# A change to a kernel

A Trainium2 kernel in Tile. Each change is traced through the code before it is run; then its result is given, and at the end why.

## The inputs

From the reference program:

~~~python
D_MODEL = 1024
BATCH = 1
SEQ = 256
DEPTH = 2
N_META = 16
D_MIX = 2 * D_MODEL
W_GRP = D_MIX // 4
CONV_K = 4
D_FF = ((8 * D_MODEL // 3 + 127) // 128) * 128
EPS = 1e-6
CHUNK = 64
LEAD_PAD = CHUNK - N_META
LRU_HEAD_DIM = 64
LRU_HEADS = W_GRP // LRU_HEAD_DIM
LRU_C = 8.0
GDN_HEAD_DIM = 128
GDN_HEADS = W_GRP // GDN_HEAD_DIM
SSD_HEAD_DIM = 64
SSD_HEADS = W_GRP // SSD_HEAD_DIM
SSD_GROUPS = 2
SSD_STATE = 128
S5_GROUP_CH = 16
S5_GROUPS = W_GRP // S5_GROUP_CH
S5_STATE = 64
IN_SPLITS = (W_GRP, W_GRP, 3 * W_GRP, W_GRP, GDN_HEADS, GDN_HEADS,
             W_GRP, W_GRP + 2 * SSD_GROUPS * SSD_STATE, SSD_HEADS, W_GRP)
D_IN = sum(IN_SPLITS)
kernel_name = "hymba_style_parallel_hybrid_trunk"
F32 = jnp.float32
_first_inputs = setup_inputs
_narrow_inputs = setup_inputs
~~~

The reference program's inputs, by name, type and shape:

~~~text
x: float32 [1, 256, 1024]
meta_tokens: float32 [16, 1024]
ffn1_norm: float32 [2, 1024]
ffn1_w_gate: float32 [2, 1024, 2816]
ffn1_w_up: float32 [2, 1024, 2816]
ffn1_w_down: float32 [2, 2816, 1024]
mix_norm: float32 [2, 1024]
w_in: float32 [2, 1024, 5136]
w_out: float32 [2, 2048, 1024]
lru_conv_w: float32 [2, 4, 512]
lru_conv_b: float32 [2, 512]
lru_w_a: float32 [2, 8, 64, 64]
lru_b_a: float32 [2, 512]
lru_w_i: float32 [2, 8, 64, 64]
lru_b_i: float32 [2, 512]
lru_lambda: float32 [2, 512]
lru_norm: float32 [2, 512]
gdn_conv_w: float32 [2, 4, 1536]
gdn_a_log: float32 [2, 4]
gdn_dt_bias: float32 [2, 4]
gdn_norm: float32 [2, 128]
ssd_conv_w: float32 [2, 4, 1024]
ssd_conv_b: float32 [2, 1024]
ssd_a_log: float32 [2, 8]
ssd_dt_bias: float32 [2, 8]
ssd_d: float32 [2, 8]
ssd_norm: float32 [2, 512]
s5_a_re: float32 [2, 32, 64]
s5_a_im: float32 [2, 32, 64]
s5_log_dt: float32 [2, 32]
s5_b_re: float32 [2, 32, 64, 16]
s5_b_im: float32 [2, 32, 64, 16]
s5_c_re: float32 [2, 32, 16, 64]
s5_c_im: float32 [2, 32, 16, 64]
s5_d: float32 [2, 512]
s5_w_glu: float32 [2, 512, 512]
s5_norm: float32 [2, 512]
ffn2_norm: float32 [2, 1024]
ffn2_w_gate: float32 [2, 1024, 2816]
ffn2_w_up: float32 [2, 1024, 2816]
ffn2_w_down: float32 [2, 2816, 1024]
final_norm: float32 [1024]
~~~

## The kernel

This version passes the check below. Parts that the changes do not touch are left out, as marked.

~~~python
import re
import numpy as np
from contextlib import ExitStack
import concourse.bass as bass
import concourse.tile as tile
from concourse import mybir
F32 = mybir.dt.float32
F32R = mybir.dt.float32r
I32 = mybir.dt.int32
AF = mybir.ActivationFunctionType
ALU = mybir.AluOpType
AX = mybir.AxisListType.X
P = 128
T = 272
L = 2
FF = 22
EPS = 1e-6
BLK = ((0, 128), (128, 128), (256, 16))
NQ = 16
NC4 = 68
COLW = (('n1', 8), ('nm', 8), ('n2', 8), ('lconv', 16), ('lcb', 4), ('lba', 4), ('lbi', 4), ('llam', 4),
        ('lnorm', 4), ('gconv', 48), ('gnorm', 1), ('sconv', 32), ('scb', 8), ('snorm', 4), ('sd', 4),
        ('d5', 4), ('n5', 4), ('dtb', 12), ('alog', 12), ('fin', 8))
COLS = {}
NS = 0
# ... lines 26 to 28 left out
IN = dict(ax=(0, 512), ag=(512, 1024), q=(1024, 1536), k=(1536, 2048), v=(2048, 2560), bz=(2560, 3072),
          beta=(3072, 3076), alpha=(3076, 3080), cz=(3080, 3592), cx=(3592, 4104), cB=(4104, 4360),
          cC=(4360, 4616), dt=(4616, 4624), du=(4624, 5136))
IN_ORDER = ('du', 'k', 'q', 'v', 'cB', 'cC', 'cx', 'bz', 'ax', 'ag', 'cz')
OUT = dict(oB=4, oA=0, oC=8, oD=12)
RAWS, AHEAD, SPLITS = 3, 3, 4
RBUFS = 1
NF, KS = 4, 5
REGION = {'rq': 1088, 'rk': 1088, 'rv': 1088, 'ra': 1728, 'rn': 1728, 'rs': 1632, 'rz': 1632, 'r0': 1088, 'r1': 1088,
          'du': 1088, 'dU': 1088, 'dp': 1088, 'cx': 1088, 'dc': 1088, 'dz': 1088, 'rx': 1536, 'rg': 1952}
AT = {
    'q2': ('rq', 'mix', 0), 'k2': ('rk', 'mix', 0), 'v2': ('rv', 'mix', 0), 'at': ('ra', 'mix', 0), 'nt': ('rn', 'mix', 0),
    'vs': ('rs', 'mix', 0), 'z': ('rz', 'mix', 0), 'zb': ('dz', 'mix', 0),
    'D0': ('r0', 'mix', 0), 'E0': ('r0', 'mix', 512), 'no0': ('r1', 'mix', 0), 'f0': ('r1', 'mix', 512),
    'ft0': ('rq', 'mix', 0), 'f20': ('r1', 'mix', 0), 'f2t0': ('rq', 'mix', 512), 'f4t0': ('r0', 'mix', 0),
    'D1': ('rk', 'mix', 0), 'E1': ('rk', 'mix', 512), 'no1': ('rz', 'mix', 0), 'f1': ('rz', 'mix', 512),
    'ft1': ('rv', 'mix', 0), 'f21': ('rz', 'mix', 1024), 'f2t1': ('rv', 'mix', 512), 'f4t1': ('rk', 'mix', 0),
    'cx': ('cx', 'mix', 0), 'cB': ('dc', 'mix', 0), 'cC': ('dc', 'mix', 544),
    'xdt': ('rx', 'mix', 0), 'cg': ('rg', 'mix', 0), 'cy': ('rg', 'mix', 864),
    'uph': ('du', 'mix', 0), 'U4': ('dU', 'mix', 0), 'yph': ('dp', 'mix', 0), 'dy': ('dp', 'mix', 0), 'X0': ('dz', 'mix', 0), 'X1': ('dz', 'mix', 276),
    'dyh': ('dU', 'out', 0), 'dyl': ('du', 'out', 0), 'ag': ('dp', 'mix', 0), 'dacc': ('rx', 'mix', 0),
    'Bst0': ('du', 'mix', 0), 'Bst1': ('dU', 'mix', 0), 'Wst0': ('rx', 'mix', 0), 'Wst1': ('rg', 'mix', 0), 'bc': ('rg', 'mix', 1280),
    'Brep': ('dc', 'mix', 0), 'pt0': ('dp', 'mix', 0), 'pt1': ('cx', 'mix', 0),
}
OUT_AT = {4: ('rq', 0, 'rk', 0), 8: ('dc', 0, 'dc', 544), 10: ('cx', 0, 'cx', 544), 12: ('dU', 0, 'du', 0)}
ACT_AT = [(r, i * T) for r in ('rq', 'rk', 'rv', 'ra', 'rn', 'rs', 'rz', 'r0', 'r1') for i in range(REGION[r] // T)]
A3 = {'lx': 0, 'x16': 256, 'x16t': 512, 'xt': 768, 'dc': 1024, 'dtc16': 1216}
STEPS_TEXT = '''
du0 du1 du2 du3 k0 k1 sm k2 di0 k3 tk ks0 ks1 q0 do0 q1 di1 ks2 ks3 q2 R0 do1 q3 qs0 qs1 v0 di2 qs2 qs3 v1 bn be0 do2 v2
R1 bg0 di3 v3 be1 R2 bg1 cB0 be2 R3 do3 bg2 cB1 be3 da0 da1 bg3 bb cC0 da2 da3 bv0 bv1 bv2 cC1 ds0 ds1 ds2 ds3 cx0 cx1
dg0 cx2 dg1 cx3 cz0 dn0 cz1 dn1 bm0 cg0 cg1 cz2 bf00 bf01 bm1 cz3 bf02 bf03 ax0 xd0 xd1 xd2 ax1 bf04 am0 bf10 bf11 ax2
am1 bs00 bs01 bf12 bf13 ax3 am2 bs02 bf14 ag0 am3 ac bs03 S0 ag1 bs04 bs10 ag2 S1 bs11 bs12 ag3 as0 as1 bz0 bs13 ce0 S2
bs14 as2 bz1 as3 bt0 S3 bz2 bt1 ce1 an0 bz3 cp0 bo00 bo10 an1 bo20 bo30 ce2 bo01 bo11 bo21 bo31 ce3 oD0 cp1 bo02 bo12
bo22 bo32 S4 oA0 cn00 S5 oB0 cn01 ce4 S6 ce5 cp2 S7 ce6 ce7 cp3 cn10 cn11 oC0 oD1 oA1 oB1 oC1
'''
STEPS = [(re.match('[a-zA-Z]+', t)[0], tuple(int(d) for d in re.sub('[a-zA-Z]', '', t))) for t in STEPS_TEXT.split()]
def weights(ap):
    first = dict(zip(IN_ORDER, np.cumsum([0] + [(IN[n][1] - IN[n][0]) // P for n in IN_ORDER])))
    src = []
    for l in range(L):
        for j in range(2):
            src += [ap['wgu'][l, j, i] for i in range(2 * FF)] + [ap['wdn'][l, j, i] for i in range(FF)]
            if j == 0:
                for name, a in STEPS:
                    if name in IN:
                        src.append(ap['win'][l, int(first[name]) + a[0]])
                    elif name in OUT:
                        src += [ap['wout'][l, a[0] * 8 + list(OUT).index(name) * 2 + i] for i in range(2)]
                    elif name == 'sm':
                        src.append(ap['w16'][l])
                    elif name == 'dg':
                        src.append(ap['wglu'][l, a[0]])
    return src
class Trunk:
    def __init__(s, tc, ctx, ap):
        s.nc, s.tc, s.ctx, s.ap = tc.nc, tc, ctx, ap
        def pool(name, bufs, space=None):
            kw = {'space': space} if space else {}
            return ctx.enter_context(tc.tile_pool(name=name, bufs=bufs, **kw))
        s.wp = pool('wp', 4)
        s.cp = pool('cp', 1)
        s.rp = pool('rp', 2)
# ... lines 91 to 94 left out
        s.src = weights(ap)
        s.loaded, s.split, s.taken = [], [], 0
# ... lines 97 to 99 left out
    def nm(s, b):
        s.n += 1
        return f'{b}{s.n}'
    def const(s, shape, name, dt=F32):
        return s.cp.tile(shape, dt, name=name, tag=name)
    def rot(s, shape, tag, bufs=2, dt=F32):
        return s.rp.tile(shape, dt, name=s.nm(tag), tag=tag, bufs=bufs)
    def tmp(s):
        return s.rot([P, T], 'r', 9)
    def reg(s, region, era, o, n, dt=F32):
        now = s.now.get(region)
        if now is None or now[0] != era:
            t = s.cp.tile([P, REGION[region]], dt, name=s.nm(region), tag=region)
            now = s.now[region] = (era, t)
        return now[1][:, o:o + n]
    def buf(s, name, shape, dt=F32):
        n = 1
        for d in shape[1:]:
            n *= d
        if name in A3:
            v = s.a3[0:shape[0], A3[name]:A3[name] + n]
        else:
            r, era, o = AT[name]
            v = s.reg(r, era, o, n, dt)[0:shape[0]]
        if len(shape) == 3:
            v = v.rearrange('p (a b) -> p a b', a=shape[1])
        elif len(shape) == 4:
            v = v.rearrange('p (a b c) -> p a b c', a=shape[1], b=shape[2])
        elif len(shape) == 5:
            v = v.rearrange('p (a b c d) -> p a b c d', a=shape[1], b=shape[2], c=shape[3])
        return v
    def yk(s, k):
        if k < 4:
            return tuple(t[:, k * T:k * T + T] for t in s.ya)
        k0 = max(j for j in OUT_AT if j <= k)
        a, oa, b, ob = OUT_AT[k0]
        o = (k - k0) * T
        return s.reg(a, 'out', oa + o, T, F32R), s.reg(b, 'out', ob + o, T, F32R)
    def act(s, i):
        r, o = ACT_AT[i]
        return s.reg(r, 'act', o, T, F32R)
    def gps(s):
        return s.pg.tile([P, 512], F32, name=s.nm('g'), tag='g')
    def mps(s):
        return s.pm.tile([P, 512], F32, name=s.nm('m'), tag='m')
    def chunk(s):
        nc = s.nc
        n = s.taken
        s.taken += 1
        while len(s.split) < min(n + 1 + AHEAD, len(s.src)):
            i = len(s.split)
            while len(s.loaded) < min(i + RAWS, len(s.src)):
                src = s.src[len(s.loaded)]
                raw = s.wp.tile([P, 1024], F32, name=s.nm('raw'), tag='raw', bufs=RAWS)
                nc.sync.dma_start(out=raw[:, 0:src.shape[-1]], in_=src)
                s.loaded.append(raw)
            w = s.src[i].shape[-1]
            raw, hi, lo = s.loaded[i], *(s.wp.tile([P, 1024], F32R, name=s.nm(t), tag=t, bufs=SPLITS) for t in ('hi', 'lo'))
            nc.scalar.activation(out=hi[:, 0:w], in_=raw[:, 0:w], func=AF.Copy)
            nc.vector.tensor_tensor(out=lo[:, 0:w], in0=raw[:, 0:w], in1=hi[:, 0:w].bitcast(F32), op=ALU.subtract)
            s.split.append((hi, lo))
        return s.split[n]
    def mm3(s, ps, w, i, xh, xl, start, stop):
        nc = s.nc
        hi, lo = (t[:, i * P:(i + 1) * P] for t in w)
        nc.tensor.matmul(ps, lhsT=hi, rhs=xh, start=start, stop=False)
        nc.tensor.matmul(ps, lhsT=hi, rhs=xl, start=False, stop=False)
        nc.tensor.matmul(ps, lhsT=lo, rhs=xh, start=False, stop=stop)
    def token_sums(s, ps, acc, n, c=0, st=1):
        for b, o in enumerate(range(0, n, P)):
            w = min(P, n - o)
            s.nc.tensor.matmul(ps[0:w, c + b * st:c + b * st + 1], lhsT=acc[:, o:o + w], rhs=s.ones[:, 0:1], start=True, stop=True)
    def rstd_tok(s, ps, n, dim, eps, c=0, st=1):
        nc = s.nc
        tok, rs = s.rot([P, 4], 'tok'), s.rot([P, 4], 'toks', 8)
        nb = (n + P - 1) // P
        for b0, b1, w in ((0, n // P, P), (n // P, nb, n % P)):
            if w and b1 > b0:
                sums = ps[0:w, c + b0 * st:c + (b1 - 1) * st + 1:st]
                if isinstance(eps, float):
                    nc.vector.tensor_scalar(out=tok[0:w, b0:b1], in0=sums, scalar1=1.0 / dim, scalar2=eps, op0=ALU.mult, op1=ALU.add)
                else:
                    nc.vector.scalar_tensor_tensor(out=tok[0:w, b0:b1], in0=sums, scalar=1.0 / dim, in1=eps[0:w, b0:b1], op0=ALU.mult, op1=ALU.add)
                nc.gpsimd.tensor_tensor(out=rs[0:w, b0:b1], in0=tok[0:w, b0:b1], in1=s.mhalf[0:w, 0:1].to_broadcast([w, b1 - b0]), op=ALU.pow)
        return rs
    def rstd_bc(s, rs, n):
        pb = s.mps()
        for b, o in enumerate(range(0, n, P)):
            w = min(P, n - o)
            s.nc.tensor.matmul(pb[:, o:o + w], lhsT=rs[0:w, b:b + 1].to_broadcast([w, P]), rhs=s.ident[0:w, 0:w], start=True, stop=True)
        return pb[:, 0:n]
    def norm_tok(s, acc, n, dim, eps):
        ps = s.mps()
        s.token_sums(ps, acc, n)
        return s.rstd_tok(ps, n, dim, eps)
    def sumsq(s, acc, y, first):
        nc = s.nc
        if first:
            nc.gpsimd.tensor_tensor(out=acc, in0=y, in1=y, op=ALU.mult)
        else:
            n = y.shape[-1]
            t = s.tmp()[:, 0:n]
            nc.gpsimd.tensor_tensor(out=t, in0=y, in1=y, op=ALU.mult)
            nc.gpsimd.tensor_tensor(out=acc, in0=acc, in1=t, op=ALU.add)
    def col(s, name, l):
        o, n = COLS[name]
        return s.sm[:, l, o:o + n]
    def consts(s):
        nc = s.nc
        s.sm = s.const([P, L, NS], 'small')
# ... lines 210 to 219 left out
    def norm_in(s, k, g, sl):
        nc = s.nc
        h = s.h[:, k, sl]
        nc.scalar.activation(out=s.xh[:, k, sl], in_=h, func=AF.Copy, scale=g[:, k:k + 1])
        nc.vector.scalar_tensor_tensor(out=s.xl[:, k, sl], in0=h, scalar=g[:, k:k + 1], in1=s.xh[:, k, sl].bitcast(F32), op0=ALU.mult, op1=ALU.subtract)
        s.sumsq(s.acc[:, sl], h, k == 0)
    def norm_x(s, g, sl, rs):
        nc = s.nc
        n = sl.stop - sl.start
        nc.scalar.activation(out=s.rstd[:, sl], in_=s.rstd_bc(rs, n), func=AF.Copy)
        for k in range(8):
            t = s.tmp()[:, 0:n]
            nc.vector.scalar_tensor_tensor(out=t, in0=s.h[:, k, sl], scalar=g[:, k:k + 1], in1=s.rstd[:, sl], op0=ALU.mult, op1=ALU.mult)
            nc.scalar.activation(out=s.xh[:, k, sl], in_=t, func=AF.Copy)
            nc.vector.tensor_tensor(out=s.xl[:, k, sl], in0=t, in1=s.xh[:, k, sl].bitcast(F32), op=ALU.subtract)
    def tiles(s, count, sl, k0, k1, w, pss):
        n = sl.stop - sl.start
        for k in range(k0, k1):
            for c in range(count):
                s.mm3(pss[c][:, 0:n], w[c], k, s.xh[:, k, sl], s.xl[:, k, sl], k == 0, k == 7)
    def one_tile(s, sl):
        w, ps = s.chunk(), s.gps()
        s.tiles(1, sl, 0, 8, [w], [ps])
        return ps
    def first_tiles(s, g, sl):
        n = sl.stop - sl.start
        w = [s.chunk() for _ in range(NF)]
        pss = [s.gps() for _ in range(NF)]
        s.tiles(NF, sl, 0, KS, w, pss)
        rs = s.norm_tok(s.acc[:, sl], n, 1024, EPS)
        s.tiles(NF, sl, KS, 8, w, pss)
        s.norm_x(g, sl, rs)
        return pss
    def ffn(s, l, gain, sl, done, hooks={}):
        nc = s.nc
        n = sl.stop - sl.start
        r = s.rstd[:, sl]
        t0 = slice(0, n)
        def scaled(ps):
            t = s.tmp()[:, t0]
            nc.vector.tensor_tensor(out=t, in0=ps[:, t0], in1=r, op=ALU.mult)
            return t
        def evac(f, g, u):
            si, a = (s.tmp()[:, t0] for _ in range(2))
            nc.scalar.activation(out=si, in_=g[:, t0], func=AF.Silu)
            nc.vector.tensor_tensor(out=a, in0=si, in1=u[:, t0], op=ALU.mult)
            ah, al = s.act(f)[:, t0], s.act(FF + f)[:, t0]
            nc.scalar.activation(out=ah, in_=a, func=AF.Copy)
            nc.vector.tensor_tensor(out=al, in0=a, in1=ah.bitcast(F32), op=ALU.subtract)
        pss = s.first_tiles(gain, sl)
        for f in range(FF):
            g, u = (scaled(pss[i]) if i < NF else s.one_tile(sl) for i in (2 * f, 2 * f + 1))
            evac(f, g, u)
            for k in hooks.get(f, ()):
                k()
        w = None
        for m in range(8):
            ps = s.gps()
            for k in range(FF):
                i = (m * FF + k) % 8
                if i == 0:
                    w = s.chunk()
                s.mm3(ps[:, t0], w, i, s.act(k)[:, t0], s.act(FF + k)[:, t0], k == 0, k == FF - 1)
            nc.vector.scalar_tensor_tensor(out=s.h[:, m, sl], in0=ps[:, t0], scalar=0.5, in1=s.h[:, m, sl], op0=ALU.mult, op1=ALU.add)
            done(m)
    def mix_consts(s):
        nc = s.nc
        s.ident, s.mle, s.bpos, s.boff = (s.const([P, w], n) for n, w in (('ident', P), ('mle', T), ('bpos', P), ('boff', P)))
        u = s.tmp()[:, 0:P]
        for t, o in ((s.ident, 0), (s.mle, 128), (u, 400), (s.bpos, 528), (s.boff, 656)):
            nc.sync.dma_start(out=t, in_=s.ap['cst'][:, o:o + t.shape[1]])
        s.ugt = s.const([P, P], 'ugt', F32R)
        nc.vector.tensor_copy(out=s.ugt, in_=u)
        s.onesr = s.const([P, P], 'onesr', F32R)
        nc.vector.tensor_copy(out=s.onesr, in_=s.ones[:, 0:1].to_broadcast([P, P]))
        s.nM = 0
        s.half = s.const([P, 1], 'half')
        nc.gpsimd.memset(s.half, 0.5)
        s.tk = s.const([P, 3, 16], 'tk')
        nc.gpsimd.memset(s.tk, 0.0)
        s.nrm = s.const([P, 3, 8], 'nrm')
        nc.gpsimd.memset(s.nrm, 1.0)
        s.tokv = s.const([P, 3, 60], 'tokv')
        s.ghr = s.const([P, 3, 12], 'ghr', F32R)
        s.gnh = s.const([P, L], 'gnh')
        nc.vector.tensor_scalar(out=s.gnh, in0=s.sm[:, :, COLS['gnorm'][0]], scalar1=0.5, scalar2=None, op0=ALU.mult)
        s.nlog = s.const([P, L, 12], 'nlog')
        o = COLS['alog'][0]
        e = s.acc_exp(s.sm[:, :, o:o + 12], [P, L, 12])
        nc.vector.tensor_scalar(out=s.nlog, in0=e, scalar1=-1.0, scalar2=None, op0=ALU.mult)
    def tiny(s, shape, tag, dt=F32):
        n = 1
        for d in shape[1:]:
            n *= d
        o = 36 * s.places.setdefault(tag, len(s.places))
        v = s.a3[0:shape[0], o:o + n]
        if dt != F32:
            v = v.bitcast(dt)
        if len(shape) == 3:
            v = v.rearrange('p (a b) -> p a b', a=shape[1])
        return v
    def acc_exp(s, x, shape):
        v = s.nc.vector
        xc, n, r, p = (s.tiny(shape, t) for t in ('x', 'n', 'r', 'p'))
# ... lines 324 to 337 left out
    def softplus(s, x, shape):
        v = s.nc.vector
        a = s.tiny(shape, 'a')
        v.scalar_tensor_tensor(out=a, in0=x, scalar=-1.0, in1=x, op0=ALU.mult, op1=ALU.min)
        u = s.acc_exp(a, shape)
        d, q, q2, p = (s.tiny(shape, t) for t in ('d', 'q', 'q2', 'p'))
# ... lines 344 to 352 left out
        v.tensor_scalar(out=m, in0=x, scalar1=0.0, scalar2=None, op0=ALU.max)
        o = s.tiny(shape, 'o')
        v.scalar_tensor_tensor(out=o, in0=p, scalar=2.0, in1=m, op0=ALU.mult, op1=ALU.add)
        return o
    def tokens(s, ps):
        nc = s.nc
        sm = s.tmp()[0:16, :]
        nc.scalar.activation(out=sm, in_=ps[0:16, 0:T], func=AF.Copy)
        return sm
    def token_scalars(s, sm, l):
        nc = s.nc
        pt = s.mps()
        for b, (o, w) in enumerate(BLK):
            nc.tensor.transpose(pt[0:w, b * 16:b * 16 + 16], sm[:, o:o + w], s.ident[0:16, 0:16])
        nc.vector.tensor_copy(out=s.tk[:, 0:2, :], in_=pt[:, 0:32].rearrange('p (b c) -> p b c', b=2))
        nc.vector.tensor_copy(out=s.tk[0:16, 2, :], in_=pt[0:16, 32:48])
        x = s.tiny([P, 3, 12], 'tx')
        nc.vector.tensor_tensor(out=x, in0=s.tk[:, :, 4:16], in1=s.col('dtb', l).unsqueeze(1).to_broadcast([P, 3, 12]), op=ALU.add)
        sp = s.softplus(x, [P, 3, 12])
        s.g = s.tokv[:, :, 0:12]
        nc.vector.tensor_tensor(out=s.g, in0=sp, in1=s.nlog[:, l, :].unsqueeze(1).to_broadcast([P, 3, 12]), op=ALU.mult)
        s.dtc = s.tokv[:, :, 24:32]
        nc.vector.tensor_scalar(out=s.dtc, in0=sp[:, :, 4:12], scalar1=0.25, scalar2=None, op0=ALU.mult)
        s.gh = s.ghr
        nc.vector.tensor_copy(out=s.gh, in_=s.g)
        s.gl = s.tokv[:, :, 12:24]
        nc.vector.tensor_tensor(out=s.gl, in0=s.g, in1=s.gh.bitcast(F32), op=ALU.subtract)
        t = s.tiny([P, 3, 4], 'tb')
        nc.scalar.activation(out=t, in_=s.tk[:, :, 0:4], func=AF.Tanh, scale=0.5)
        s.beta = s.tokv[:, :, 32:36]
        nc.vector.tensor_scalar(out=s.beta, in0=t, scalar1=0.5, scalar2=0.5, op0=ALU.mult, op1=ALU.add)
    def decay_in(s, hh):
        nc = s.nc
        r = [s.rot([P, 432], 'R' + x, RBUFS, F32R) for x in 'hl']
        for t, g in zip(r, (s.gh.bitcast(F32), s.gl)):
            nc.gpsimd.tensor_scalar(out=t[:, 0:272], in0=s.mle, scalar1=g[:, 0, hh:hh + 1], scalar2=1.0, op0=ALU.mult, op1=ALU.mult)
            nc.gpsimd.tensor_scalar(out=t[:, 272:416], in0=s.mle[:, 0:144], scalar1=g[:, 1, hh:hh + 1], scalar2=1.0, op0=ALU.mult, op1=ALU.mult)
            nc.gpsimd.tensor_scalar(out=t[0:16, 416:432], in0=s.mle[0:16, 0:16], scalar1=g[0:16, 2, hh:hh + 1], scalar2=1.0, op0=ALU.mult, op1=ALU.mult)
        return r
    def decay(s, r):
        nc = s.nc
        ps = s.mps()
# ... lines 395 to 407 left out
    def causal(s, e):
        for a, w in ((0, 128), (272, 128), (416, 16)):
            s.nc.gpsimd.affine_select(out=e[0:w, a:a + w], in_=e[0:w, a:a + w], pattern=[[1, w]], compare_op=ALU.is_ge, fill=0.0, base=0, channel_multiplier=-1)
    def conv(s, ps, dst, taps, bias=None):
        nc = s.nc
        if bias is None:
            nc.scalar.activation(out=dst, in_=ps[:, 0:T], func=AF.Copy, scale=taps[:, 3:4])
        else:
            nc.scalar.activation(out=dst, in_=ps[:, 0:T], func=AF.Identity, scale=taps[:, 3:4], bias=bias)
        t = s.tmp()
        nc.scalar.activation(out=t[:, 1:T], in_=ps[:, 0:T - 1], func=AF.Copy, scale=taps[:, 2:3])
        for j in range(2):
            o = 3 - j
            nc.vector.scalar_tensor_tensor(out=dst[:, o:T], in0=ps[:, 0:T - o], scalar=taps[:, j:j + 1], in1=dst[:, o:T], op0=ALU.mult, op1=ALU.add)
        nc.gpsimd.tensor_tensor(out=dst[:, 1:T], in0=dst[:, 1:T], in1=t[:, 1:T], op=ALU.add)
    def silu2(s, x, dst):
        nc = s.nc
        t = s.tmp()
        nc.scalar.activation(out=t, in_=x, func=AF.Tanh, scale=0.5)
        nc.vector.scalar_tensor_tensor(out=dst, in0=t, scalar=1.0, in1=x, op0=ALU.add, op1=ALU.mult)
    def conv_silu(s, ps, dst, taps, bias=None):
        c = s.tmp()
        s.conv(ps, c, taps, bias)
        s.silu2(c, dst)
    def ysplit(s, y, k):
        nc = s.nc
        hi, lo = s.yk(k)
        nc.scalar.activation(out=hi, in_=y, func=AF.Copy)
        nc.vector.tensor_tensor(out=lo, in0=y, in1=hi.bitcast(F32), op=ALU.subtract)
    def b_unit(s, ps, kind, i, l):
        ft = {'q': 0, 'k': 4, 'v': 8}[kind] + i
        c = s.col('gconv', l)[:, ft * 4:ft * 4 + 4]
        if i == 0:
            s.__dict__[kind + '2'] = s.buf(kind + '2', [P, 4, T])
            if kind == 'k':
                s.psn = s.mps()
        dst = s.__dict__[kind + '2'][:, i, :]
        s.conv_silu(ps, dst, c)
    def b_sums(s, kind, i):
        t = s.tmp()
        x = s.__dict__[kind + '2'][:, i, :]
        s.nc.gpsimd.tensor_tensor(out=t, in0=x, in1=x, op=ALU.mult)
        s.token_sums(s.psn, t, T, i + (4 if kind == 'q' else 0), 8)
# ... lines 451 to 461 left out
        s.epq = s.tokv[:, :, 44:48]
        nc.vector.tensor_scalar(out=s.epq, in0=s.nrm[:, :, 4:8], scalar1=4 * 128 * EPS, scalar2=None, op0=ALU.mult)
    def b_decay(s, h):
        s.be[h] = s.decay(s.R[h])
        s.causal(s.be[h])
# ... lines 467 to 473 left out
        for src, is_q in ((k, 0), (q, 1)):
# ... lines 475 to 484 left out
    def b_values(s, b):
        nc = s.nc
        if b == 0:
            s.vs = s.buf('vs', [P, 3, 4, 128])
        o, w = BLK[b]
        ps = s.mps()
        for h in range(4):
            nc.tensor.transpose(ps[0:w, h * 128:h * 128 + 128], s.v2[:, h, o:o + w], s.ident)
        for h in range(4):
            nc.scalar.activation(out=s.vs[0:w, b, h], in_=ps[0:w, h * 128:h * 128 + 128], func=AF.Copy, scale=s.rki[0:w, b, h:h + 1])
    def b_blocks(s):
        nc = s.nc
        scr = s.dp.tile([1, 68 * 2064], F32, name=s.nm('scr'), tag='scr')
        s2 = s.dp.tile([2, 68 * 256], F32, name=s.nm('s2'), tag='s2')
# ... lines 499 to 514 left out
        for j, (src, dst) in enumerate(((x, dc), (xt, dtc))):
# ... lines 516 to 523 left out
    def mm4(s, lhs, rhs):
        ps = s.mps()
        for h in range(4):
            s.nc.tensor.matmul(ps[:, h * 128:h * 128 + 128], lhsT=lhs(h), rhs=rhs(h), start=True, stop=True)
        return ps
    def b_masks(s, b):
        nc = s.nc
        g = lambda n: s.buf(f'{n}{b}', [P, 4, 128])
        m = s.bm[b] = {n: g(n) for n in ('D', 'E', 'no', 'f', 'ft', 'f2', 'f2t', 'f4t')}
        a = (0, 272)[b]
        mask = s.bpos.rearrange('p (b t) -> p b t', t=16).unsqueeze(1).to_broadcast([P, 4, 8, 16])
        for eng, dst, src in ((nc.vector, m['D'], s.dc), (nc.gpsimd, m['E'], s.dtc16)):
            eng.tensor_tensor(out=dst.rearrange('p h (b t) -> p h b t', t=16), in0=src[:, b].unsqueeze(2).to_broadcast([P, 4, 8, 16]), in1=mask, op=ALU.mult)
        nc.gpsimd.tensor_tensor(out=m['no'], in0=s.nt[:, :, a:a + 128], in1=s.boff.unsqueeze(1).to_broadcast([P, 4, 128]), op=ALU.mult)
    def b_factor(s, b, j):
        nc = s.nc
        dst, a, c = (('f', 'no', 'D'), ('ft', 'D', 'no'), ('f2', 'ft', 'f'), ('f2t', 'f', 'ft'), ('f4t', 'f2', 'f2t'))[j]
        m = s.bm[b]
        ps = s.mm4(lambda h: m[a][:, h, :], lambda h: m[c][:, h, :])
        flat = m[dst].rearrange('p h c -> p (h c)')
        if j % 2 == 0:
            nc.scalar.activation(out=flat, in_=ps, func=AF.Copy)
        else:
            nc.vector.tensor_copy(out=flat, in_=ps)
# ... lines 548 to 567 left out
    def b_tail(s, j):
        nc = s.nc
        ps = s.mps()
        x = s.vs[0:16, 2]
        p4 = ps[0:16, :].rearrange('p (h d) -> p h d', h=4)
        if j == 0:
# ... lines 574 to 582 left out
    def b_out(s, h, l, j):
        nc = s.nc
        y = s.zb[:, h, :]
        if j == 0:
            ps = s.mps()
            nc.tensor.matmul(ps[:, 0:272], lhsT=s.vs[:, 0, h, :], rhs=s.at[:, h, 0:272], start=True, stop=False)
            nc.tensor.matmul(ps[:, 128:272], lhsT=s.vs[:, 1, h, :], rhs=s.at[:, h, 272:416], start=False, stop=False)
            nc.tensor.matmul(ps[:, 256:272], lhsT=s.vs[0:16, 2, h, :], rhs=s.at[0:16, h, 416:432], start=False, stop=True)
            t = s.bt[h] = s.tmp()
            nc.scalar.activation(out=t, in_=ps[:, 0:T], func=AF.Square)
            nc.vector.scalar_tensor_tensor(out=y, in0=ps[:, 0:T], scalar=s.gnh[:, l:l + 1], in1=y, op0=ALU.mult, op1=ALU.mult)
        elif j == 1:
            pn = s.mps()
            s.token_sums(pn, s.bt[h], T)
            s.bt[h] = s.rstd_tok(pn, T, 128, s.epq[:, :, h])
        else:
            pb = s.rstd_bc(s.bt[h], T)
            o = s.tmp()
            nc.vector.tensor_tensor(out=o, in0=y, in1=pb, op=ALU.mult)
            s.ysplit(o, 4 + h)
    def c_unit(s, ps, kind, i, l):
        ft = {'x': 0, 'B': 4, 'C': 6}[kind] + i
        if i == 0:
            s.__dict__['c' + kind] = s.buf('c' + kind, [P, 4 if kind == 'x' else 2, T])
        s.conv_silu(ps, s.__dict__['c' + kind][:, i, :], s.col('sconv', l)[:, ft * 4:ft * 4 + 4], s.col('scb', l)[:, ft:ft + 1])
    def c_xdt(s, b):
        nc = s.nc
        if b == 0:
            s.xdt = s.buf('xdt', [P, 3, 8, 64])
        o, w = BLK[b]
        ps = s.mps()
        for i in range(4):
            nc.tensor.transpose(ps[0:w, i * 128:i * 128 + 128], s.cx[:, i, o:o + w], s.ident)
        nc.vector.tensor_tensor(out=s.xdt[0:w, b], in0=ps[0:w, :].rearrange('p (h d) -> p h d', h=8), in1=s.dtc[0:w, b, :].unsqueeze(2).to_broadcast([w, 8, 64]), op=ALU.mult)
    def c_gram(s, g):
        nc = s.nc
        if g == 0:
            s.cg = s.buf('cg', [P, 2, 432])
        B, C = s.cB[:, g, :], s.cC[:, g, :]
        ps = s.mps()
# ... lines 623 to 629 left out
    def c_decay(s, h):
        e = s.ce[h] = s.decay(s.R[4 + h])
        gt = s.cg[:, h // 4, :]
        s.nc.vector.tensor_tensor(out=e[:, 0:416], in0=gt[:, 0:416], in1=e[:, 0:416], op=ALU.mult)
        s.nc.vector.tensor_tensor(out=e[0:16, 416:432], in0=gt[0:16, 416:432], in1=e[0:16, 416:432], op=ALU.mult)
    def c_pair(s, i, l):
        nc = s.nc
        ps = s.mps()
# ... lines 638 to 650 left out
    def c_norm(s, g, l, j):
        if j == 0:
            s.cacc[g] = s.norm_tok(s.cacc[g], T, 256, 16 * EPS)
        else:
            pb = s.rstd_bc(s.cacc[g], T)
            for k in (2 * g, 2 * g + 1):
                o = s.tmp()
                s.nc.vector.scalar_tensor_tensor(out=o, in0=s.cy[:, k, :], scalar=s.col('snorm', l)[:, k:k + 1], in1=pb, op0=ALU.mult, op1=ALU.mult)
                s.ysplit(o, 8 + k)
    def a_consts(s):
        nc = s.nc
        c = COLS
        cut = lambda n: s.sm[:, :, c[n][0]:c[n][0] + c[n][1]]
        m = s.tiny([P, 2, 4], 'lm')
        nc.vector.tensor_scalar(out=m, in0=cut('llam'), scalar1=-1.0, scalar2=None, op0=ALU.mult)
        sp = s.softplus(m, [P, 2, 4])
        s.sp2 = s.const([P, 2, 4], 'sp2')
        nc.vector.tensor_scalar(out=s.sp2, in0=sp, scalar1=2.0, scalar2=None, op0=ALU.mult)
        s.hb = s.const([P, 2, 8], 'hb')
        o = c['lba'][0]
        nc.vector.tensor_scalar(out=s.hb, in0=s.sm[:, :, o:o + 8], scalar1=0.5, scalar2=None, op0=ALU.mult)
    def gelu2(s, x, dst):
        nc = s.nc
        q, t = s.tmp(), s.tmp()
        nc.scalar.activation(out=q, in_=x, func=AF.Square)
        nc.vector.scalar_tensor_tensor(out=q, in0=q, scalar=1.0 / 0.044715, in1=x, op0=ALU.add, op1=ALU.mult)
        nc.scalar.activation(out=t, in_=q, func=AF.Tanh, scale=0.7978845608028654 * 0.044715)
        nc.vector.scalar_tensor_tensor(out=dst, in0=t, scalar=1.0, in1=x, op0=ALU.add, op1=ALU.mult)
    def a_unit(s, ps, i, l):
        nc = s.nc
        if i == 0:
            t = [s.rot([P, w], n, 1) for n, w in (('s5a', 1840), ('s5b', 1792))]
            s.at_, s.ab_ = (x[:, 0:4 * T].rearrange('p (k t) -> p k t', k=4) for x in t)
            lw = [x[:, 4 * T:4 * T + 512].rearrange('p (i j c) -> p i j c', i=2, j=2) for x in t]
            for x, k in zip(lw, (0, 2)):
                nc.sync.dma_start(out=x, in_=s.ap['lw'][l, k:k + 2].rearrange('i p j c -> p i j c'))
            s.lw = [lw[k // 2][:, k % 2] for k in range(4)]
        s.ax[i] = s.tmp()
        s.conv(ps, s.ax[i], s.col('lconv', l)[:, i * 4:i * 4 + 4], s.col('lcb', l)[:, i:i + 1])
    def a_gates(s, i, l):
        nc = s.nc
        xc, w = s.ax[i], s.lw[i]
        pr, pi = s.mps(), s.mps()
        nc.tensor.matmul(pr[:, 0:T], lhsT=w[:, 0, :], rhs=xc, start=True, stop=True)
        nc.tensor.matmul(pi[:, 0:T], lhsT=w[:, 1, :], rhs=xc, start=True, stop=True)
        t = s.at_[:, i, :]
        sp = s.sp2[:, l, i:i + 1]
        r, g = s.tmp(), s.tmp()
        nc.scalar.activation(out=r, in_=pr[:, 0:T], func=AF.Tanh, scale=0.5, bias=s.hb[:, l, i:i + 1])
        nc.scalar.activation(out=t, in_=r, func=AF.Tanh, scale=sp, bias=sp)
        nc.scalar.activation(out=g, in_=pi[:, 0:T], func=AF.Tanh, scale=0.5, bias=s.hb[:, l, 4 + i:5 + i])
        nc.vector.scalar_tensor_tensor(out=s.ab_[:, i, :], in0=g, scalar=1.0, in1=xc, op0=ALU.add, op1=ALU.mult)
    def a_coef(s):
        nc = s.nc
        sq = [s.tmp() for _ in range(4)]
        for i in range(4):
            nc.scalar.activation(out=sq[i], in_=s.at_[:, i, :], func=AF.Sqrt)
        for i in range(4):
            t, b = s.at_[:, i, :], s.ab_[:, i, :]
            r = s.tmp()
            nc.vector.tensor_scalar(out=t, in0=t, scalar1=1.0, scalar2=None, op0=ALU.add)
            nc.vector.reciprocal(out=r, in_=t)
            nc.vector.tensor_scalar(out=t, in0=r, scalar1=2.0, scalar2=-1.0, op0=ALU.mult, op1=ALU.add)
            nc.gpsimd.tensor_tensor(out=b, in0=b, in1=sq[i], op=ALU.mult)
            nc.gpsimd.tensor_tensor(out=b, in0=b, in1=r, op=ALU.mult)
    def a_gate(s, ps, i):
        if i == 0:
            s.ag = s.buf('ag', [P, 4, T])
        s.gelu2(ps[:, 0:T], s.ag[:, i, :])
    def a_scan(s, i):
        nc = s.nc
        r = s.tmp()
        nc.vector.tensor_tensor_scan(out=r, data0=s.at_[:, i, :], data1=s.ab_[:, i, :], initial=0.0, op0=ALU.mult, op1=ALU.add)
        y = s.ag[:, i, :]
        nc.vector.tensor_tensor(out=y, in0=y, in1=r, op=ALU.mult)
        if i == 0:
            s.aacc = s.rot([P, T], 'cacc', 3)
        s.sumsq(s.aacc, y, i == 0)
    def a_norm(s, l, j):
        if j == 0:
            s.aacc = s.norm_tok(s.aacc, T, 512, 4 * EPS)
        else:
            s.ya = [s.rot([P, w], n, 1, F32R)[:, 0:4 * T] for n, w in (('s5a', 1840), ('s5b', 1792))]
            pb = s.rstd_bc(s.aacc, T)
            for i in range(4):
                o = s.tmp()
                s.nc.vector.scalar_tensor_tensor(out=o, in0=s.ag[:, i, :], scalar=s.col('lnorm', l)[:, i:i + 1], in1=pb, op0=ALU.mult, op1=ALU.mult)
                s.ysplit(o, i)
    def d_consts(s):
# ... lines 740 to 742 left out
        W = [P, L, NQ]
        s5 = s.const([P, 3, L, NQ], 's5p')
        nc.sync.dma_start(out=s5, in_=s.ap['s5p'])
        mul, add, sub = ALU.mult, ALU.add, ALU.subtract
# ... lines 747 to 758 left out
        MG = 12582912.0
# ... lines 760 to 780 left out
        K = lambda t: s.const(W, t)
# ... lines 782 to 784 left out
        def rot(oc, os, a, b, c, d):
            tt(t, b, d, mul)
            tt(oc, a, c, mul)
            tt(oc, oc, t, sub)
            tt(t, b, c, mul)
            tt(os, a, d, mul)
            tt(os, os, t, add)
# ... lines 792 to 817 left out
        s.spill = [[s.dp.tile([P, 3632], F32, name=f'spill{l}{u}', tag=f'spill{l}{u}') for u in range(4)] for l in range(L)]
    def d_part_a(s, t):
        cut = lambda o, n, pat, **k: t[:, o:o + n].rearrange(pat, **k)
        return cut(0, 1024, 'p (r q c) -> p r q c', r=2, q=4), cut(1024, 544, 'p (r q c) -> p r q c', r=2, q=4), cut(1568, 272, 'p (q c) -> p q c', q=4)
    def d_part_b(s, t):
        cut = lambda o, n, pat, **k: t[:, o:o + n].rearrange(pat, **k)
        return cut(0, 1280, 'p (r q t c) -> p r q t c', r=2, q=4, t=5), cut(1280, 512, 'p (q j c) -> p q j c', q=4, j=4)
    def d_load(s, l, u):
        ta, tb = s.rot([P, 1840], 's5a', 1), s.rot([P, 1792], 's5b', 1)
        s.nc.sync.dma_start(out=ta, in_=s.spill[l][u][:, 0:1840])
        s.nc.sync.dma_start(out=tb, in_=s.spill[l][u][:, 1840:3632])
        return s.d_part_a(ta) + s.d_part_b(tb)
    def pair(s, g, n):
        s.turn ^= 2
        p = s.buf('pt0' if g is s.nc.gpsimd else 'pt1', [P, 4, 4, 64])
        return p[:, s.turn, :, 0:n], p[:, s.turn + 1, :, 0:n]
    def cmul(s, g, ore, oim, a, b, c, d, neg=False):
        n = c.shape[-1]
        t0, t1 = s.pair(g, n)
        g.tensor_tensor(out=t0, in0=b, in1=d, op=ALU.mult)
        g.tensor_tensor(out=t1, in0=a, in1=c, op=ALU.mult)
        g.tensor_tensor(out=ore, in0=t1, in1=t0, op=ALU.add if neg else ALU.subtract)
        t0, t1 = s.pair(g, n)
        g.tensor_tensor(out=t0, in0=b, in1=c, op=ALU.mult)
        g.tensor_tensor(out=t1, in0=a, in1=d, op=ALU.mult)
        g.tensor_tensor(out=oim, in0=t0, in1=t1, op=ALU.subtract if neg else ALU.add)
    def d_powers(s, l, u):
        g = s.nc.gpsimd
        raw = s.buf('bc', [P, 4, 4, 32])
# ... lines 847 to 849 left out
        B = s.buf(f'Bst{u % 2}', [P, 2, 4, 4, 32])
# ... lines 851 to 853 left out
        W = s.buf(f'Wst{u % 2}', [P, 2, 4, 5, 32])
# ... lines 855 to 858 left out
    def d_mats(s, l, u):
# ... lines 860 to 862 left out
        B, W = s.buf(f'Bst{u % 2}', [P, 2, 4, 4, 32]), s.buf(f'Wst{u % 2}', [P, 2, 4, 5, 32])
        ta, tw = s.rot([P, 1840], 's5a', 1), s.rot([P, 1792], 's5b', 1)
        F, tb, m4 = s.d_part_a(ta)
        H = s.d_part_b(tw)[1]
# ... lines 867 to 872 left out
        R = s.buf('Brep', [P, 2, 4, P])
        for r in range(2):
            nc.scalar.activation(out=R[:, r].rearrange('p q (j c) -> p q j c', j=4), in_=B[:, r, :, 3:4, :].to_broadcast([P, 4, 4, 32]), func=AF.Copy)
        ps = s.mps()
# ... lines 877 to 914 left out
    def d_in(s, u, m):
        nc = s.nc
        mul, add, sub = ALU.mult, ALU.add, ALU.subtract
# ... lines 918 to 939 left out
        X = s.Xs
# ... lines 941 to 947 left out
    def d_out(s, u, m):
        nc = s.nc
        W, H = m[3:5]
        X = s.Xs
        ps = s.mps()
# ... lines 953 to 962 left out
    def d_act(s, f, l):
        nc = s.nc
        if f == 0:
            s.dy = s.buf('dy', [P, 4, T])
        fl = lambda t: t[:, f].rearrange('p j c -> p (j c)')
        x = s.tmp()
        nc.vector.scalar_tensor_tensor(out=x, in0=fl(s.uph), scalar=s.col('d5', l)[:, f:f + 1], in1=fl(s.yph), op0=ALU.mult, op1=ALU.add)
        s.gelu2(x, s.dy[:, f])
    def d_split(s, f):
        nc = s.nc
        if f == 0:
            s.dyh, s.dyl = (s.buf(n, [P, 4, T], F32R) for n in ('dyh', 'dyl'))
        nc.scalar.activation(out=s.dyh[:, f], in_=s.dy[:, f], func=AF.Copy)
        nc.vector.tensor_tensor(out=s.dyl[:, f], in0=s.dy[:, f], in1=s.dyh[:, f].bitcast(F32), op=ALU.subtract)
    def d_glu(s, i):
        nc = s.nc
        if i == 0:
            s.dacc = s.buf('dacc', [P, T])
        w = s.chunk()
        for m in (2 * i, 2 * i + 1):
            ps = s.gps()
            for k in range(4):
                s.mm3(ps[:, 0:T], w, (m % 2) * 4 + k, s.dyh[:, k], s.dyl[:, k], k == 0, k == 3)
            t = s.tmp()
            nc.scalar.activation(out=t, in_=ps[:, 0:T], func=AF.Tanh, scale=0.25)
            o = s.dy[:, m]
            nc.vector.scalar_tensor_tensor(out=o, in0=t, scalar=1.0, in1=o, op0=ALU.add, op1=ALU.mult)
            s.sumsq(s.dacc, o, m == 0)
    def d_norm(s, l, j):
        if j == 0:
            s.dacc = s.norm_tok(s.dacc, T, 512, 16 * EPS)
        else:
            pb = s.rstd_bc(s.dacc, T)
            for m in range(4):
                o = s.tmp()
                s.nc.vector.scalar_tensor_tensor(out=o.rearrange('p (c j) -> p j c', j=4), in0=s.dy[:, m].rearrange('p (j c) -> p j c', j=4), scalar=s.col('n5', l)[:, m:m + 1], in1=pb.rearrange('p (j c) -> p j c', j=4), op0=ALU.mult, op1=ALU.mult)
                s.ysplit(o, 12 + m)
    def unit(s, name, i, ps, l):
# ... lines 1001 to 1004 left out
        elif name in ('cB', 'cC', 'cx'):
            s.c_unit(ps, name[1], i, l)
        elif name == 'ax':
            s.a_unit(ps, i, l)
        elif name == 'ag':
            s.a_gate(ps, i)
        else:
            if i == 0:
                s.__dict__[name] = s.buf({'bz': 'zb', 'cz': 'cy'}[name], [P, 4, T])
            s.silu2(ps[:, 0:T], s.__dict__[name][:, i, :])
            s.zb, s.cy = s.__dict__.get('bz'), s.__dict__.get('cz')
    def small_tile(s):
        hi, lo = s.chunk()
        ps = s.gps()
        for k in range(8):
            c = slice(16 * k, 16 * k + 16)
            for j, (w, x) in enumerate(((hi, s.xh), (hi, s.xl), (lo, s.xh))):
                s.nc.tensor.matmul(ps[0:16, 0:T], lhsT=w[:, c], rhs=x[:, k, :], start=k + j == 0, stop=k == 7 and j == 2)
        return ps
    def out_tiles(s, quad, k0, first, last, sl, done):
        n = sl.stop - sl.start
        if first:
            s.ops = [s.gps() for _ in range(4)]
        for pr in range(2):
            w = s.chunk()
            for m in (2 * pr, 2 * pr + 1):
                for k in range(4):
                    hi, lo = (t[:, sl] for t in s.yk(k0 + k))
                    s.mm3(s.ops[m][:, 0:n], w, (m % 2) * 4 + k, hi, lo, first and k == 0, last and k == 3)
        if last:
            for i in range(4):
                m = quad * 4 + i
                s.nc.vector.tensor_tensor(out=s.h[:, m, sl], in0=s.ops[i][:, 0:n], in1=s.h[:, m, sl], op=ALU.add)
                done(m)
    def mixing(s, l, sl, done):
        s.R, s.be, s.ce, s.bm, s.bt, s.cacc, s.ax = ({} for _ in range(7))
        s5 = {}
        def small():
            s.sm16 = s.tokens(s.small_tile())
        def d_in(u):
            s5[u] = s.d_load(l, u)
            s.d_in(u, s5[u])
        def rin(h):
            s.R[h] = s.decay_in(h)
        do = dict(
            sm=small, tk=lambda: s.token_scalars(s.sm16, l), R=rin, S=lambda h: rin(4 + h),
            di=d_in, do=lambda u: s.d_out(u, s5[u]), da=lambda f: s.d_act(f, l), ds=s.d_split, dg=s.d_glu, dn=lambda j: s.d_norm(l, j),
            ks=lambda i: s.b_sums('k', i), qs=lambda i: s.b_sums('q', i), bn=lambda: s.b_norms(), bv=s.b_values, be=s.b_decay, bg=s.b_gram,
            bb=lambda: s.b_blocks(), bm=s.b_masks, bf=s.b_factor, bs=s.b_solve, bt=s.b_tail, bo=lambda h, j: s.b_out(h, l, j),
            xd=s.c_xdt, cg=s.c_gram, ce=s.c_decay, cp=lambda i: s.c_pair(i, l), cn=lambda g, j: s.c_norm(g, l, j),
            am=lambda i: s.a_gates(i, l), ac=lambda: s.a_coef(), an=lambda j: s.a_norm(l, j))
        do['as'] = s.a_scan
        full = slice(0, T)
        pss = s.first_tiles(s.col('nm', l), full)
        n, outs = 0, [0, 0]
        for name, a in STEPS:
            if name in IN:
                s.unit(name, a[0], pss[n] if n < NF else s.one_tile(full), l)
                n += 1
            elif name in OUT:
                q = a[0]
                s.out_tiles(q, OUT[name], outs[q] == 0, outs[q] == 3, sl, done)
                outs[q] += 1
            else:
                do[name](*a)
    def run(s):
        nc = s.nc
        s.dq = nc.sync
        s.consts()
        full, tail = slice(0, T), slice(16, T)
        for k in range(0, 8, 2):
            nc.sync.dma_start(out=s.h[:, k:k + 2, :], in_=s.ap['h0'][:, k:k + 2, :])
        for k in range(8):
            s.norm_in(k, s.col('n1', 0), full)
        s.mix_consts()
        s.a_consts()
        s.d_consts()
        for l in range(L):
            last = l == L - 1
            s.d_powers(l, 0)
            s.d_powers(l, 1)
            hooks = {7: [lambda: s.d_mats(l, 0), lambda: s.d_powers(l, 2)], 12: [lambda: s.d_mats(l, 1), lambda: s.d_powers(l, 3)],
                     16: [lambda: s.d_mats(l, 2)], 20: [lambda: s.d_mats(l, 3)]}
            s.ffn(l, s.col('n1', l), full, lambda m: s.norm_in(m, s.col('nm', l), full), hooks)
            sl = tail if last else full
            s.mixing(l, sl, lambda m: s.norm_in(m, s.col('n2', l), sl))
            if last:
                s.ffn(l, s.col('n2', l), sl, lambda m: s.sumsq(s.acc[:, sl], s.h[:, m, sl], m == 0))
            else:
                s.ffn(l, s.col('n2', l), sl, lambda m: s.norm_in(m, s.col('n1', l + 1), sl))
        pb = s.rstd_bc(s.norm_tok(s.acc[:, tail], 256, 1024, EPS), 256)
        for k in range(8):
            o = s.tmp()[:, 0:256]
            nc.vector.scalar_tensor_tensor(out=o, in0=s.h[:, k, tail], scalar=s.col('fin', 0)[:, k:k + 1], in1=pb, op0=ALU.mult, op1=ALU.mult)
            nc.sync.dma_start(out=s.ap['out'][:, k, :], in_=o)
def fm(v):
    return v.reshape(-1, P).T
def conv_taps(w):
    return w.T.reshape(-1, P, 4).transpose(1, 0, 2).reshape(P, -1)
def arrays_of(a):
# ... lines 1105 to 1121 left out
    lw = np.zeros((L, 4, P, 2, P), np.float32)
    sm = np.zeros((P, L, NS), np.float32)
    s5b = np.zeros((L, 4, P, 4, 4, 32), np.float32)
    for l in two:
# ... lines 1126 to 1157 left out
        for n, (o, w) in COLS.items():
            sm[:, l, o:o + w] = small[n]
        for j, n in enumerate(('s5_b_re', 's5_b_im', 's5_c_re', 's5_c_im')):
            t = a[n][l] if j < 2 else a[n][l].transpose(0, 2, 1)
# ... lines 1162 to 1167 left out
    b = i // 16
    out['cst'] = np.concatenate([np.eye(P), i[:, None] <= np.arange(T)[None], i[:, None] > i[None], b[:, None] == b[None], b[None] > b[:, None]], 1).astype(np.float32)
    out.update(win=win, w16=w16, wout=wout, wglu=wglu, lw=lw, small=sm, s5b=s5b)
    return {n: np.ascontiguousarray(v) for n, v in out.items()}
def program(nc, tc, ap):
    with ExitStack() as ctx:
        Trunk(tc, ctx, ap).run()
def kernel(**inputs):
    import concourse.bacc as bacc
    from concourse.bass_utils import run_bass_kernel_spmd
    arrays = arrays_of({n: np.asarray(v) for n, v in inputs.items()})
    nc = bacc.Bacc("TRN2", target_bir_lowering=False, num_devices=1)
    ap = {n: nc.dram_tensor(f"in_{n}_dram", v.shape, mybir.dt.from_np(v.dtype), kind="ExternalInput").ap() for n, v in arrays.items()}
    ap['out'] = nc.dram_tensor("out_0_dram", (P, 8, 256), F32, kind="ExternalOutput").ap()
    with tile.TileContext(nc, schedule_with_timeline_sim=True) as tc:
        program(nc, tc, ap)
    r = run_bass_kernel_spmd(nc, [{f"in_{n}_dram": v for n, v in arrays.items()}], core_ids=[0])
    got = r.results[0]["out_0_dram"]
    return np.ascontiguousarray(got.transpose(2, 1, 0).reshape(1, 256, 1024))
~~~

## The check

Each version is built for the chip and then run in the instruction-level simulator with its race detector on. The run must end, and the outputs must be finite and agree with the reference within bounds. A version can fail by a data race, a semaphore race, a deadlock, NaN or inf, wrong values, a read of memory that it has not written, or a refusal by the build. The simulator fills memory that was never written with NaN and refuses most reads of bytes that still belong to an earlier tile. Tile gives a tile its slot at its first write; tiles of one tag take their slots in the order in which the code first writes them, while other ready work may be reordered; a deadlock over slots is found when the kernel is built. The race detector takes semaphore waits and drains, with what follows from them, as order. Queue order serves between TensorE's matmuls and transposes, except in the row-tile case below; on another engine it does not order a compute instruction's write after an earlier compute instruction's read, whatever the distance. It also counts as data races, when nothing orders them, two engines on one PSUM bank and 32-partition quadrant, reads included; two matmuls from different row tiles of one tiling mode into one bank and quadrant; and two Pool instructions in which different Q7 cores both read or both write the same 16 partitions, the cores being counted from each operand's start partition. A wait on an engine's compute instruction covers its earlier compute instructions. Most reads of SBUF or PSUM bytes last written under another tensor's name are refused, padding included.

## Change 1, to the kernel above

~~~diff
--- before.py
+++ after.py
@@ -142,11 +142,9 @@
         return s.pg.tile([P, 512], F32, name=s.nm('g'), tag='g')
     def mps(s):
         return s.pm.tile([P, 512], F32, name=s.nm('m'), tag='m')
-    def chunk(s):
-        nc = s.nc
-        n = s.taken
-        s.taken += 1
-        while len(s.split) < min(n + 1 + AHEAD, len(s.src)):
+    def ahead(s, n):
+        nc = s.nc
+        while len(s.split) < min(s.taken + n, len(s.src)):
             i = len(s.split)
             while len(s.loaded) < min(i + RAWS, len(s.src)):
                 src = s.src[len(s.loaded)]
@@ -158,7 +156,10 @@
             nc.scalar.activation(out=hi[:, 0:w], in_=raw[:, 0:w], func=AF.Copy)
             nc.vector.tensor_tensor(out=lo[:, 0:w], in0=raw[:, 0:w], in1=hi[:, 0:w].bitcast(F32), op=ALU.subtract)
             s.split.append((hi, lo))
-        return s.split[n]
+    def chunk(s):
+        s.ahead(1)
+        s.taken += 1
+        return s.split[s.taken - 1]
     def mm3(s, ps, w, i, xh, xl, start, stop):
         nc = s.nc
         hi, lo = (t[:, i * P:(i + 1) * P] for t in w)
@@ -240,6 +241,7 @@
     def one_tile(s, sl):
         w, ps = s.chunk(), s.gps()
         s.tiles(1, sl, 0, 8, [w], [ps])
+        s.ahead(AHEAD)
         return ps
     def first_tiles(s, g, sl):
         n = sl.stop - sl.start
@@ -249,6 +251,7 @@
         rs = s.norm_tok(s.acc[:, sl], n, 1024, EPS)
         s.tiles(NF, sl, KS, 8, w, pss)
         s.norm_x(g, sl, rs)
+        s.ahead(AHEAD)
         return pss
     def ffn(s, l, gain, sl, done, hooks={}):
         nc = s.nc
@@ -280,6 +283,8 @@
                 if i == 0:
                     w = s.chunk()
                 s.mm3(ps[:, t0], w, i, s.act(k)[:, t0], s.act(FF + k)[:, t0], k == 0, k == FF - 1)
+                if i == 7:
+                    s.ahead(AHEAD)
             nc.vector.scalar_tensor_tensor(out=s.h[:, m, sl], in0=ps[:, t0], scalar=0.5, in1=s.h[:, m, sl], op0=ALU.mult, op1=ALU.add)
             done(m)
     def mix_consts(s):
@@ -988,6 +993,7 @@
             o = s.dy[:, m]
             nc.vector.scalar_tensor_tensor(out=o, in0=t, scalar=1.0, in1=o, op0=ALU.add, op1=ALU.mult)
             s.sumsq(s.dacc, o, m == 0)
+        s.ahead(AHEAD)
     def d_norm(s, l, j):
         if j == 0:
             s.dacc = s.norm_tok(s.dacc, T, 512, 16 * EPS)
@@ -1020,6 +1026,7 @@
             c = slice(16 * k, 16 * k + 16)
             for j, (w, x) in enumerate(((hi, s.xh), (hi, s.xl), (lo, s.xh))):
                 s.nc.tensor.matmul(ps[0:16, 0:T], lhsT=w[:, c], rhs=x[:, k, :], start=k + j == 0, stop=k == 7 and j == 2)
+        s.ahead(AHEAD)
         return ps
     def out_tiles(s, quad, k0, first, last, sl, done):
         n = sl.stop - sl.start
@@ -1031,6 +1038,7 @@
                 for k in range(4):
                     hi, lo = (t[:, sl] for t in s.yk(k0 + k))
                     s.mm3(s.ops[m][:, 0:n], w, (m % 2) * 4 + k, hi, lo, first and k == 0, last and k == 3)
+            s.ahead(AHEAD)
         if last:
             for i in range(4):
                 m = quad * 4 + i
@@ -1171,7 +1179,8 @@
     return {n: np.ascontiguousarray(v) for n, v in out.items()}
 def program(nc, tc, ap):
     with ExitStack() as ctx:
-        Trunk(tc, ctx, ap).run()
+        with tc.manual_schedule():
+            Trunk(tc, ctx, ap).run()
 def kernel(**inputs):
     import concourse.bacc as bacc
     from concourse.bass_utils import run_bass_kernel_spmd
~~~

### Trace

**Step 1. The hunks, in order.**
- `chunk` splits into `ahead(n)`, bounded by `s.taken + n`, and a `chunk` that calls `ahead(1)`. Tags `raw` (3), `hi` and `lo` (4 each) are touched.
- `one_tile`, `first_tiles`, the down loop of `ffn` (at `i == 7`), `d_glu`, `small_tile` and `out_tiles` (per `pr`) each gain `s.ahead(AHEAD)` after their matmuls.
- `program` wraps the trunk in `tc.manual_schedule()`. No tile, shape or tag changes here. The order of each engine's instructions becomes the order of the code, so every tag is touched, among them `r`, `Rh`, `Rl`, `toks`, `cacc`, `g`, `m` and the regions.

**Step 2. Do the weight tags fit in code order?** Four `hi` slots exist. `first_tiles` begins with `taken = 0`: four `chunk()` calls split 0, 1, 2, 3 and fill the four slots. After both `s.tiles(...)` calls, `ahead(3)` splits 4, 5, 6 into the slots of 0, 1, 2, whose matmuls are already issued. `one_tile` then takes 4 (`ahead(1)` finds `len(split) = 7`, no work), issues its 24 matmuls and splits 7 into the slot of 3.

At a later `first_tiles` with `taken = t`, splits t to t+2 exist. The fourth call splits t+3 into the slot of t-1, read only by finished code. The old bound would have split t+6 inside the fourth call, ahead of the readers of t+2; the new bound removes that.

**Step 3. The raw tiles.** At split `i`, loads reach `i + 2`. Load `i + 2` takes the slot of `i - 1`, whose two readers, the ACT copy and the VectorE subtract, were traced in the previous pass of the loop. At the end, `min(..., len(s.src))` clips both. This closes.

**Step 4. The down loop.** `8 * 22 = 176` blocks make exactly 22 chunks. `i == 7` is met at block 7, 15, ..., 175, each time after the last `mm3` on `w`. A chunk that straddles `m` (blocks 16 to 23 over m = 0 and 1) is still held in `w` and is not overwritten: `ahead` waits for block 23. In `out_tiles` and `d_glu` the added call follows the last use of `w`. In `small_tile` too. No fault in the weight stream.

**Step 5. PSUM tag `g`.** `pss` holds four tiles, used by `du0` to `du3` before the first `one_tile`. `s.ops` holds four from `oD0` to `oC0`; the steps between them contain no input unit and no `dg`, so no other `gps()` falls there. `oD1` comes after `oC0`. At most four are live in code order. The pool size is in left-out lines, but `NF` tiles were already needed together.

**Step 6. Tag `r`, nine slots.** `ax0`, `ax1`, `ax2` are held when `am0` asks for two more: five. `a_coef` holds four `sq` and one `r`. The `bt` tiles are four from `bo30` to `bo01`, with small additions. The printed code stays within nine; some users are left out.

**Step 7. Tags `Rh` and `Rl`, one slot each (`RBUFS = 1`).** `decay_in` writes `r = [s.rot([P, 432], 'R' + x, RBUFS, F32R) for x in 'hl']` on Pool, and `decay(s.R[h])` takes the pair. For the first four heads the steps are `R0`, `be0`, `R1`, `be1`, `R2`, `be2`, `R3`, `be3`: each read comes before the next write, so one slot suffices.

For the second four, `S=lambda h: rin(4 + h)` writes and `c_decay` reads through `s.decay(s.R[4 + h])`. The list is:

`S0 ag1 bs04 bs10 ag2 S1 bs11 bs12 ag3 as0 as1 bz0 bs13 ce0 S2 bs14 as2 bz1 as3 bt0 S3 bz2 bt1 ce1 an0 bz3 cp0 bo00 bo10 an1 bo20 bo30 ce2`.

`S1` comes before `ce0`, `S2` before `ce1`, `S3` before `ce1` and `ce2`. In code order, the first write of pair 5 at `S1` asks for the only slot while pair 4 still has its readers ahead at `ce0`. Before the change the scheduler could place ready `ce0` work ahead of `S1`. Under a kept code order it cannot where the two stand on one queue.

**Step 8. Is that only late, or a cycle?** The engines have separate queues, so a blocked Pool does not by itself stop the others. Most of the `decay` body is left out, but the pair is passed to it and its product is the `e` that `c_decay` multiplies; the question is whether the queues can still reach it.

- `S1` on Pool waits for the readers in `ce0`. The printed work between them, `ag3`, `as0`, `as1` and the matmuls of `bz0`, can run on the other engines; `as0` and `as1` leave their `sumsq` behind on Pool. With `bs` left out, this wait might resolve by the queues alone.
- `S2` waits for `ce1`. `S3` stands behind it and waits for the readers of pair 6, which are in `ce2`.
- `an0` calls `norm_tok`, then `rstd_tok`, whose `nc.gpsimd.tensor_tensor(... op=ALU.pow)` writes `rs`. It stands on Pool after `S3`.
- `an1` calls `s.rstd_bc(s.aacc, T)`, a TensorE matmul with `lhsT=rs[...]`, which waits for that `pow`. It stands before `ce2`.

The Trainium skill's GPSIMD page describes one instruction broadcast from the sequencer to every core's queue, and its PSUM page gives strict FIFO for the GpSimd queue. The `pow` cannot pass a blocked `S3`. TensorE matmuls keep program order as well, as its TensorE page states, so matmuls of `ce2` cannot pass `an1`.

The cycle is: `S3` waits for `ce2`; `ce2` is behind `an1`; `an1` waits for the `pow` of `an0`; that `pow` is behind `S3`. The finding no longer rests on how the builder treats a late release at `S1`: if releases must precede in code order it stops at `S1`, and otherwise the wait graph closes at `S3`. If `decay` consumed the pair on another engine, `S1` would still precede its release in code order.

**Step 9. Remaining tags.** `toks` has eight slots and at most four `bt` results plus one or two norms live. `cacc` has three: `aacc` ends at `an0`, before `cp0`. `psn` keeps one `m` slot from `ks0` to the norms; with slots from a free pool the others rotate. `s5a` and `s5b` alternate: `di0 do0 di1 do1 ...` each finish before the next load, and `a_unit` follows `do3`. Nothing earlier was found there.

**Step 10. Weighing.** The weight stream is sound, and no race or numerical change follows from moving splits. The single-slot `Rh`/`Rl` pair was served by reordering that the new context removes. The conflict is fixed by the `STEPS` order and `RBUFS = 1`, and is met in the first layer on every schedule that keeps code order. The forecast is a slot deadlock reported while building. The remaining doubt is whether `manual_schedule` keeps code order as its name says.

Verdict before the run: it deadlocks (chance of passing: 5 in 100).

### Result

The version deadlocked.

~~~text
DeadlockException: Deadlock detected!
Tile Rh830_5716 (needed by I-5718, InstTensorScalarPtr from kernel.py::393) is waiting for a slot of tag 'Rh' of pool 'rp' (bufs=1); all of that tag's slots are held by Rh808_5591.
Tile raw857_5890 (needed by I-5891, InstDMACopy from kernel.py::152) is waiting for a slot of tag 'raw' of pool 'wp' (bufs=3); all of that tag's slots are held by raw823_5684, raw836_5765, raw846_5823.
If the tiles on a line above must be live at the same time, raise bufs= for their tag or give some of them another tag.
  line 1191, in kernel: with tile.TileContext(nc, schedule_with_timeline_sim=True) as tc:
~~~

## Trying a fix

Step 7 found it: Rh830, first written by I-5718 at `S1`, asks for the one `Rh` slot that Rh808 of `S0` holds until `ce0`. The raw857 line is likely a follow-on. Moving each `S` behind the preceding `ce` cures it; `S5`, `S6` and `S7` are moved too.

~~~diff
--- before.py
+++ after.py
@@ -58,7 +58,7 @@
 R1 bg0 di3 v3 be1 R2 bg1 cB0 be2 R3 do3 bg2 cB1 be3 da0 da1 bg3 bb cC0 da2 da3 bv0 bv1 bv2 cC1 ds0 ds1 ds2 ds3 cx0 cx1
 dg0 cx2 dg1 cx3 cz0 dn0 cz1 dn1 bm0 cg0 cg1 cz2 bf00 bf01 bm1 cz3 bf02 bf03 ax0 xd0 xd1 xd2 ax1 bf04 am0 bf10 bf11 ax2
-am1 bs00 bs01 bf12 bf13 ax3 am2 bs02 bf14 ag0 am3 ac bs03 S0 ag1 bs04 bs10 ag2 S1 bs11 bs12 ag3 as0 as1 bz0 bs13 ce0 S2
-bs14 as2 bz1 as3 bt0 S3 bz2 bt1 ce1 an0 bz3 cp0 bo00 bo10 an1 bo20 bo30 ce2 bo01 bo11 bo21 bo31 ce3 oD0 cp1 bo02 bo12
-bo22 bo32 S4 oA0 cn00 S5 oB0 cn01 ce4 S6 ce5 cp2 S7 ce6 ce7 cp3 cn10 cn11 oC0 oD1 oA1 oB1 oC1
+am1 bs00 bs01 bf12 bf13 ax3 am2 bs02 bf14 ag0 am3 ac bs03 S0 ag1 bs04 bs10 ag2 bs11 bs12 ag3 as0 as1 bz0 bs13 ce0 S1
+bs14 as2 bz1 as3 bt0 bz2 bt1 ce1 S2 an0 bz3 cp0 bo00 bo10 an1 bo20 bo30 ce2 S3 bo01 bo11 bo21 bo31 ce3 oD0 cp1 bo02 bo12
+bo22 bo32 S4 oA0 cn00 oB0 cn01 ce4 S5 ce5 S6 cp2 ce6 S7 ce7 cp3 cn10 cn11 oC0 oD1 oA1 oB1 oC1
 '''
 STEPS = [(re.match('[a-zA-Z]+', t)[0], tuple(int(d) for d in re.sub('[a-zA-Z]', '', t))) for t in STEPS_TEXT.split()]
~~~

Every `S` now follows the `ce` that reads the previous pair, so one slot of `Rh` and of `Rl` serves all heads in code order. No tile is added, the order of weight chunks is unchanged, and no `ce` changes place against the other consumers. The remaining risk is a second slot conflict later in the list or in left-out code, among `r`, `m` or the decay outputs, which this early stop hid. Chance of passing: 77 in 100.

The patched version passed the check.

The run confirms that the new order of `STEPS` builds and passes with one slot; the patched version was not run on a chip. It cures the fault. It gives up placing an `S` in `STEPS` before the `ce` that reads the previous pair. "I-5718 at `S1`" and "of `S0` holds until `ce0`" are false: the steps are `S2` and `S1`, and the slot is held until `ce1`. "Every `S` now follows the `ce`" leaves out `S0`, which follows `be3`. The moves of `S1`, `S3` and `S5` to `S7` were not tested apart from that of `S2`, so the run does not show that each was needed.

## Why change 1 failed

`manual_schedule()` keeps the order of the code, while tag `Rh` has one slot. `STEPS` put `S2` before `ce1`, although `ce1` reads the pair that `S1` wrote, so `S2`'s Pool multiply waited for those readers. Counting `nm` calls through `bs11 bs12 ag3 as0 as1 bz0 bs13 ce0` places the stop there, with one name per `bs` step and two for `ce0`, whose bodies are left out; the raw names fall at `bz0`, `bz1`, `bz2` and `bz3` by the same count, with one name each for `bt0` and `bt1` and two for `ce1`.

`S1` before `ce0` has the same shape, yet it got through. The printed code does not show what separates the two waits.

The unchanged kernel has the same `STEPS` and `RBUFS`; its scheduler could order ready work differently. The rule, slots given at first write in code order, is the check's.

On a chip. The build stops while the instructions are being ordered, so no program exists and nothing reaches a chip.

The trace in hindsight. Step 7 decided it: one `Rh` slot, with `S` steps ahead of the `ce` steps that free it. The place of the stop was wrong. Step 8's "if releases must precede in code order it stops at `S1`, and otherwise the wait graph closes at `S3`" is false: by the name count the stop is at `S2`, so `an0`, `an1` and `ce2` were not needed. Step 6's "`ax0`, `ax1`, `ax2` are held when `am0` asks for two more: five" is false: `ax2` follows `am0`, so two are held and the sum is four. Steps 5 and 6 rested partly on left-out lines, as did step 8 on the body of `decay`. The first result settles the doubt whether code order is kept. The weight stream of steps 2 to 4 recounts correctly, and it stands unchanged in the patched version, which passed.

To carry over. When a change fixes the schedule to code order, list for each tag the step that first writes each tile and the step that last reads it, and look for a later write that needs the same slot and stands between them. With one slot that is the next tile of the tag. Such a write waits for the reader, and it is a deadlock when the reader in turn depends on work queued behind that write.
